# A change to a kernel

A Trainium2 kernel in raw Bass. Each change is traced through the code before it is run; then its result is given, and at the end why.

## The inputs

From the reference program:

~~~python
D_MODEL = 1024
BATCH = 1
SEQ = 512
DEPTH = 2
EPS = 1e-6
NEG_INF = -1e30
FORCED_SCORE = 1e9
NSA_HEADS = 8
NSA_KV_GROUPS = 2
NSA_HEAD_DIM = 64
CMP_BLOCK = 32
CMP_STRIDE = 16
CMP_HIDDEN = 256
SEL_BLOCK = 64
SEL_TOP_N = 16
WINDOW = 512
NSA_Q_BLOCK = 64
MLA_HEADS = 8
MLA_Q_RANK = 256
MLA_KV_RANK = 128
MLA_NOPE_DIM = 64
MLA_ROPE_DIM = 32
MLA_V_DIM = 64
ROPE_THETA = 10000.0
ATTN_Q_BLOCK = 128
REL_BUCKETS = 32
REL_MAX_DIST = 128
CONV_WIDTH = 3
D_FF = 2816
N_EXPERTS = 8
TOP_K = 2
D_FF_EXPERT = 1408
MOE_ROW_BLOCK = 256
NSA_Q_W = NSA_HEADS * NSA_HEAD_DIM
NSA_KV_W = NSA_KV_GROUPS * NSA_HEAD_DIM
NSA_GATE_W = NSA_HEADS * 3
EVEN_IN_SIZES = (NSA_Q_W,) + (NSA_KV_W,) * 6 + (NSA_GATE_W, MLA_Q_RANK, MLA_KV_RANK, MLA_ROPE_DIM)
EVEN_IN_W = sum(EVEN_IN_SIZES)
MIX_OUT_W = NSA_HEADS * NSA_HEAD_DIM + MLA_HEADS * MLA_V_DIM
CHUNK = 64
SSM_WIDTH = D_MODEL // 4
SSM_GROUP = 16
SSM_GROUPS = SSM_WIDTH // SSM_GROUP
SSM_STATE = 64
GMLP_WIDTH = D_MODEL // 4
def setup_inputs(seed=0):
    out = dict(first_inputs(seed))
    for name, value in second_inputs(seed + 1).items():
        if name != "x":
            out[name + "_2"] = value
    return out
def setup_inputs(seed=0):
    import zlib
    import numpy as np
    out = dict(_drawn_inputs(seed))
    spreads = {}
    factors = {'nsa_q_norm': 7.212,
     'nsa_k_norm': 3.805,
     'nsa_cmp_pos': 2.939,
     'mla_cq_norm': 3.705,
     'mla_ckv_norm': 3.895,
     'mla_q_norm': 4.744,
     'mla_k_norm': 5.407,
     'moe_b_router': 3.222,
     'attn_norm_g_2': 3.213,
     'ssm_a_re_2': 64.0,
     'ssm_a_im_2': 38.568,
     'ssm_log_dt_2': 40.048,
     'ssm_b_re_2': 53.88,
     'ssm_b_im_2': 53.64,
     'ssm_c_re_2': 54.096,
     'ssm_c_im_2': 54.704,
     'ssm_b_glu_2': 64.0,
     'gmlp_v_g_2': 8.0,
     'gmlp_b_s_2': 7.371,
     'q_norm_g_2': 8.0,
     'k_norm_g_2': 8.0,
     'lambda_k2_2': 3.829,
     'subln_g_2': 40.933,
     'ffn_norm_g_2': 4.272,
     'conv_b_2': 4.24}
    for name, (base, spread) in spreads.items():
        noise = np.random.default_rng([zlib.crc32(name.encode()), seed]).standard_normal(out[name].shape)
        drawn = base * np.exp(spread * noise) if base else spread * noise
        out[name] = jnp.asarray(drawn.astype(out[name].dtype))
    for name, factor in factors.items():
        out[name] = (out[name] * factor).astype(out[name].dtype)
    return out
~~~

## The kernel

This version passes the check below. Parts that the changes do not touch are left out, as marked.

~~~python
import math
from contextlib import ExitStack
import numpy as np
import concourse.bass as bass
from concourse import mybir
F32 = mybir.dt.float32
F32R = mybir.dt.float32r
I32 = mybir.dt.int32
U32 = mybir.dt.uint32
ALU = mybir.AluOpType
AXIS = mybir.AxisListType
ACT = mybir.ActivationFunctionType
P = 128
T = 512
NT = T // P
D = 1024
KD = D // P
# ... lines 18 to 22 left out
NE, FE = 8, 1408
KE = FE // P
CAP = 160
TAIL = CAP - P
SHARED = 6
VECS = 544
PER_BANK = 512 // CAP
# ... lines 30 to 40 left out
S5_ROUNDS = 2 * L2
# ... lines 42 to 45 left out
UNIT = SLOT // 2
UNITS = 3
# ... lines 48 to 60 left out
def shape_constants():
# ... lines 62 to 64 left out
        at, w = CONST[name]
        a = np.asarray(a, f)
        c[:a.shape[0], at:at + w] = a
    put("ident", np.eye(P))
# ... lines 69 to 73 left out
    for m, start, half in ((rotm, 64, 16), (rotd, 0, 32), (rotd, 64, 32)):
# ... lines 75 to 79 left out
    row, col = np.arange(P)[:, None], np.arange(T)[None, :]
    put("bandm", np.where(row + T - P - col >= 0, 0, -BIG))
    put("bandd", np.where((col - (T - P)) // 64 <= row // 64, 0, -BIG))
# ... lines 83 to 98 left out
    put("iota", np.tile(np.arange(CAP), (P, 1)))
# ... lines 100 to 117 left out
def build(nc, A, out, upto=99):
    ctx = ExitStack()
    with ctx:
        def sb(name, n):
            return ctx.enter_context(nc.sbuf_tensor(name, [P, n], F32))
        x = sb("x", NT * D)[:, :].rearrange("p (t d) -> p t d", t=NT)
        turns = ExitStack()
        x_hi = turns.enter_context(nc.sbuf_tensor("x_hi", [P, KD * T], F32R))[:, :].rearrange("p (k t) -> p k t", k=KD)
        turns.close()
# ... lines 127 to 130 left out
        turns = ExitStack()
        turns.close()
        hid_r = turns.enter_context(nc.sbuf_tensor("hid_parts", [P, 2 * KE * T], F32R))
        x_lo = turns.enter_context(nc.sbuf_tensor("x_lo", [P, KD * T], F32R))[:, :].rearrange("p (k t) -> p k t", k=KD)
        unit_r = turns.enter_context(nc.sbuf_tensor("unit_parts", [P, UNITS * 2 * UNIT], F32R))
        turns.enter_context(nc.sbuf_tensor("between", [P, 25856 - 2 * KE * T - KD * T - UNITS * 2 * UNIT], F32))
# ... lines 137 to 142 stand in the diff
        small = sb("small", 638)
# ... lines 144 to 150 stand in the diff
        heads_dram = nc.dram_tensor("head_parts", (2 * P * HEAD_ROW,), F32R).ap().rearrange(
            "(a p n) -> a p n", a=2, p=P)
        s5_dram = nc.dram_tensor("s5_stream", (L2 * 8 * P * S5_ROW,), F32).ap().rearrange(
            "(l j p n) -> l j p n", l=L2, j=8, p=P)
        def region(base, *dims):
            n = int(np.prod(dims))
            ap = arena[:, base:base + n]
            if len(dims) == 2:
                return ap.rearrange("p (a b) -> p a b", a=dims[0])
            return ap
        def c(name):
            at, w = CONST[name]
            return cst[:, at:at + w]
# ... lines 164 to 174 left out
        otok = region(18688, NT, D)
        SCR = 22784
# ... lines 177 to 187 left out
        xn = region(SCR, 2, D)
        junk = region(SCR + 2 * D, D)
# ... lines 190 to 201 left out
        sg = region(SCR, 2, T)
# ... lines 203 to 207 left out
        hid_hi = hid_r[:, 0:KE * T].rearrange("p (k t) -> p k t", k=KE)
        hid_lo = hid_r[:, KE * T:2 * KE * T].rearrange("p (k t) -> p k t", k=KE)
        unit_buf = unit_r[:, :].rearrange("p (u a n) -> p u a n", u=UNITS, a=2)
        rows_in = region(0, 4, D)
        rows_out = region(4 * D, 2, D)
# ... lines 213 to 223 stand in the diff
        kD = region(5120, 4, T)
        vD = region(7168, NT, T)
        yg = region(17408, 2, T)
# ... lines 227 to 233 left out
        s5_wide = region(15360, 2, D)
# ... lines 235 to 259 left out
        rstd = small_cols(4)
# ... lines 261 to 272 left out
        wtok = small_cols(32)
        wtmp = small_cols(32)
        routed = small_cols(32)
        slot_of = small_cols(32)
# ... lines 277 to 280 left out
        sub_s = small_cols(16)
        sub_l = small_cols(16)
        sub_r = small_cols(16)
# ... lines 284 to 290 stand in the diff
            at, w = S5_AT[name]
            return sp_[:, at:at + w]
        made = {}
        def S(name):
            if name not in made:
                made[name] = ctx.enter_context(nc.semaphore(name))
            return made[name]
# ... lines 298 to 313 left out
        def wait_filled(eng, key):
            eng.wait_ge(*filled_sem(key))
            return bank(key)
        def drained_sem(key):
            return (over_drained if over(key) else bank_drained)[number[key] % BANKS]
        def wait_drained(eng, key):
            eng.wait_ge(drained_sem(key), number[key] // BANKS + 1)
# ... lines 321 to 362 left out
        def group(name, raws, n_rows, width, mean, gains, dst, rot=None, final=None):
            return dict(name=name, raws=raws, rows=n_rows, w=width, mean=mean, gains=gains, dst=dst, rot=rot,
# ... lines 365 to 451 left out
        def _(pe):
            def claim(key):
                n = tiles[over(key)]
                tiles[over(key)] += 1
                assert key not in number, key
                number[key] = n
                if n >= BANKS:
                    pe.wait_ge(drained_sem(key), n // BANKS)
                return psum[n % BANKS]
            def fill(ins, key):
                ins.then_inc(filled_sem(key)[0], 1)
# ... lines 463 to 503 left out
            def tmajor3(stage, s, kh, a_hi, a_lo, W, c0=0, halves=2, ready=None):
                for n in range(halves):
                    ps = [claim(("dn", s, n, t)) for t in range(NT)]
                    for k0 in range(0, kh, 4):
# ... lines 508 to 527 left out
                        if k0 + kn == kh:
                            for u in us:
                                units[u][3] = filled_sem(("dn", s, n, NT - 1))
# ... lines 531 to 635 left out
            def turn_mix(s, src, tiles, first):
# ... lines 637 to 643 left out
                wait_splits(first + NT * ((tiles + 3) // 4))
# ... lines 645 to 674 left out
            pe.wait_ge(S("rows_in"), rows_total)
# ... lines 676 to 689 left out
            def mm1(g):
# ... lines 691 to 765 left out
                elif name[:2] == "mq":
                    h = int(name[2])
                    if h == 0:
# ... lines 769 to 775 left out
                        fill(ins, ("vcr",))
# ... lines 777 to 779 left out
                    ps = claim(key)
# ... lines 781 to 783 left out
                    fill(ins, key)
                    if h == 7:
                        release_by(key)
                elif name[:2] == "mk":
# ... lines 788 to 792 left out
                    ps = claim(key)
                    pe.matmul(ps[0:64, :], mm1.w[:, h * P:h * P + 64], ckvT, start=True, stop=True)
                    fill(pe.matmul(ps[64:96, :], c("ident")[64:96, 64:96], krT[64:96, :], start=True, stop=True), key)
            normed(groups1, "g1", mm1)
            wv = mm1.w[:, 0:D].rearrange("p (h d) -> p h d", h=8)[:, :, 64:128]
            for t in range(NT):
                ps = claim(("vm", t))
                fill(pe.matmul(ps[:, :], ckvT[:, t * P:(t + 1) * P], wv, start=True, stop=True), ("vm", t))
# ... lines 801 to 818 left out
            for j in range(KD):
                us = pair_chunk("od", W[:, D + j * P:D + (j + 1) * P], W[:, 2 * D + j * P:2 * D + (j + 1) * P])
# ... lines 821 to 832 left out
            ps = claim(("router",))
# ... lines 834 to 837 left out
            fill(ins, ("router",))
            release_by(("router",))
            ps = claim(("places",))
# ... lines 841 to 843 left out
                    pe.matmul(ps[:, t * 8:(t + 1) * 8], c("before" if a == t else "mean128"),
                              routed[:, a * 8:(a + 1) * 8], start=a == 0, stop=a == t)
            for t in range(NT):
# ... lines 847 to 862 stand in the diff
                else:
                    wait_drained(pe, ("yt", e, PER_BANK))
                for b, w in ((0, P), (1, TAIL)):
                    ps = claim(("yb", e, half, b))
                    for q in range(4):
                        ins = pe.transpose(ps[0:w, q * P:(q + 1) * P], yT[:, 4 * half + q, b * P:b * P + w],
                                           c("ident"))
                    fill(ins, ("yb", e, half, b))
            def turn_s5(q):
                pe.wait_ge(S("s5_wide_ready"), q + 1)
                for i in range(4):
                    ps = claim(("s5x", q, i))
                    for k in range(4):
# ... lines 876 to 882 stand in the diff
                         (lambda e=e: turn_y(e - 1, 1)) if e else None)
                if e + 1 < NE:
                    gather(e + 1)
                wait_drained(pe, ("up", f"moe{e}", KE - 1, 1))
                for m0 in range(0, KD, PER_BANK):
                    ps = claim(("yt", e, m0))
                    for m in range(m0, min(KD, m0 + PER_BANK)):
                        w = chunk((0, KE, P, A["moe_w_down"][0, e][:, m * P:(m + 1) * P]))
                        for k in range(KE):
                            ins = pe.matmul(ps[:, (m - m0) * CAP:(m - m0 + 1) * CAP], w[:, k * P:(k + 1) * P],
                                            hidE[:, k, :], start=k == 0, stop=k == KE - 1)
                        if m + 1 < min(KD, m0 + PER_BANK):
                            used[0] += 1
                            ins.then_inc(S("rows_used"), 1)
                            chunks[-1][2] = (S("rows_used"), used[0])
                    fill(ins, ("yt", e, m0))
                    release_by(("yt", e, m0))
# ... lines 900 to 906 stand in the diff
                for i in range(BANKS):
                    n = tiles[False] - 1 - i
                    pe.wait_ge(bank_drained[n % BANKS], n // BANKS + 1)
                for e in range(NE):
                    up_pairs(f"over{e}", KE, A["moe_w_gate"][0, e], A["moe_w_up"][0, e])
                    wait_drained(pe, ("up", f"over{e}", KE - 1, 1))
                    tmajor(f"over{e}", KE, lambda k, e=e: hid[:, 11 * (e % 2) + k, :], A["moe_w_down"][0, e])
                for t in range(NT):
                    wait_drained(pe, ("dn", f"over{NE - 1}", 1, t))
            if upto <= 5:
                return
            for l in range(L2):
# ... lines 919 to 926 left out
                ps = claim(("wt", l))
                pe.wait_ge(S("wn_ready"), l + 1)
                for h in range(4):
                    ins = pe.transpose(ps[:, h * P:(h + 1) * P], wn[:, h, :], c("ident"))
                fill(ins, ("wt", l))
# ... lines 932 to 940 left out
                def spatial_gate():
                    wait_drained(pe, ("wt", l))
                    for t in range(NT):
                        ps = claim(("sgu", l, t))
# ... lines 945 to 948 left out
                        fill(ins, ("sgu", l, t))
                def state_in(i):
                    n = 8 * l + i
                    pe.wait_ge(s5_landed[i % S5_BUFS], 32 * (s5_nth(l, i) + 1))
                    for m in range(3):
                        ps = claim(("bu", l, i, m))
                        fill(pe.matmul(ps[:, :], s5_mats[i % S5_BUFS][:, m, :], uT[:, i // 4, :], start=True, stop=True),
                             ("bu", l, i, m))
                def state_out(i):
                    ps = claim(("yp", l, i))
# ... lines 959 to 962 left out
                    fill(ins, ("yp", l, i))
# ... lines 964 to 966 left out
                wait_drained(pe, ("dn", f"vd{l}", 0, NT - 1))
# ... lines 968 to 979 left out
                for m in range(2):
                    ps = claim(("glu", l, m))
# ... lines 982 to 997 left out
        def _(sp):
            for t in range(NT):
                sp.dma_start(x[:, t, :], A["x"][0, t * P:(t + 1) * P, :]).then_inc(x_in[t], 16)
            def load(queue, n, sems):
# ... lines 1002 to 1004 left out
                for part in parts:
                    at, kn, w, src = part[:4]
                    pitch = part[4] if len(part) > 4 else w
# ... lines 1008 to 1014 left out
            def load_s5(l, i0, i1):
                for i in range(i0, i1):
# ... lines 1017 to 1020 left out
                    elif i < S5_BUFS:
# ... lines 1022 to 1029 left out
            for n in range(len(chunks) + 1):
                if n in before_over:
                    sp.wait_ge(S("most_ready"), 1)
                    n_tokens = sp.value_load(most_i[0:1, 0:1], min_val=0, max_val=T)
                    with sp.If(n_tokens > CAP):
# ... lines 1035 to 1038 left out
                        for t in range(NT):
                            wait_drained(sp, ("dn", f"over{NE - 1}", 1, t))
# ... lines 1041 to 1045 left out
            for t in range(NT):
                wait_drained(sp, ("dn", last_down, 1, t))
# ... lines 1048 to 1050 left out
        def _(act):
            n_link = [0]
            def link(ins):
                n_link[0] += 1
                ins.then_inc(S("act_chain"), 1)
                act.wait_ge(S("act_chain"), n_link[0])
            def drain(ins, key):
                ins.then_inc(drained_sem(key), 1)
# ... lines 1059 to 1062 left out
            for dst, src in row_pieces():
                act.dma_start(dst, src).then_inc(S("rows_in"), 16)
# ... lines 1065 to 1067 left out
            def norm_stage(s):
# ... lines 1069 to 1071 left out
                ln_exp_table()
                def scaled(t):
                    act.activation(xn_of(s, t), x[:, t, :], ACT.Copy, scale=rstd[:, t:t + 1])\
# ... lines 1075 to 1083 stand in the diff
                    link(act.activation(junk, x[:, t, :], ACT.Square, accum_out=ssq[:, t:t + 1]))
                    link(act.activation(lnv[:, t:t + 1], ssq[:, t:t + 1], ACT.Ln, scale=1.0 / D, bias=c("eps")))
                    link(act.activation(rstd[:, t:t + 1], lnv[:, t:t + 1], ACT.Exp, scale=-0.5))
# ... lines 1087 to 1095 left out
            def round_tile(dst):
# ... lines 1097 to 1101 left out
                act.activation(dst, src, ACT.Copy).then_inc(S("tile_rounded"), 1)
# ... lines 1103 to 1134 left out
            def attention(stage, first=-2, end=None):
                base, todo = steps[stage]
                for i in range(first, len(todo) if end is None else end):
# ... lines 1138 to 1147 left out
                    if 0 <= i + 1 < len(todo):
# ... lines 1149 to 1156 left out
                        drain(act.activation(pT_buf[0:w, j % 2, 0:kts * P], ps[0:w, 0:kts * P], ACT.Copy), ("T", j))
            def turn_mix(s, tiles, first):
                for t in range(NT):
                    for half in range((tiles + 3) // 4):
                        wait_drained(act, ("mt", s, t, half))
                        n = min(4, tiles - 4 * half)
                        k0 = first + 4 * half
                        round_tile(x_hi[:, k0:k0 + n, t * P:(t + 1) * P])
            norm_stage("ev_mix")
            for h in range(HN):
                for a, w in ((0, 512), (512, REV - 512)):
                    ps = wait_filled(act, ("t5", h, a))
                    drain(act.activation(t5rows[:, h, a:a + w], ps[:, 0:w], ACT.Copy), ("t5", h, a))
# ... lines 1170 to 1172 left out
            def pre1(g):
# ... lines 1174 to 1178 left out
                if g["name"] == "kw":
                    for kv in range(2):
                        for gr in range(2):
# ... lines 1182 to 1184 left out
                            act.activation(z[0:64, :], ps[0:64, :], ACT.Copy)
                            drain(act.activation(z[64:128, 0:T - 1], ps[64:128, 1:T], ACT.Copy), key)
                elif g["name"] == "cq":
                    for t in range(NT):
                        ps = wait_filled(act, ("vs", t))
                        act.activation(vsw[:, t, :], ps[:, 0:256], ACT.Copy)
                        drain(act.activation(gat[:, t * 24:(t + 1) * 24], ps[:, 256:280], ACT.Sigmoid), ("vs", t))
                elif g["name"] == "kc":
                    ps = wait_filled(act, ("kr",))
                    drain(act.activation(krT[64:96, :], ps[64:96, :], ACT.Copy), ("kr",))
# ... lines 1195 to 1199 left out
                elif g["name"] == "mq0":
                    ps = wait_filled(act, ("vcr",))
                    drain(act.activation(vc[0:NC, :], ps[0:NC, 0:P], ACT.Copy), ("vcr",))
            normed(groups1, "g1", pre1)
            for t in range(NT):
                ps = wait_filled(act, ("vm", t))
                drain(act.activation(vm[:, t, :], ps[:, :], ACT.Copy), ("vm", t))
            attention("a1")
            turn_mix("m1", 8, 0)
            if upto <= 2:
                return
# ... lines 1211 to 1217 stand in the diff
                    key = ("up", s, j, 0)
                    if n >= 2:
                        wait_drained(act, pair_keys[n - 2])
# ... lines 1221 to 1228 stand in the diff
                        silu_pairs("ffn1", 1, first=j)
                    if j > KE * half:
                        wait_drained(act, ("up", "ffn1", j - 1, 1))
                        round_tile(hid_hi[:, (j - 1) % KE, :])
# ... lines 1233 to 1239 left out
            for j in range(KD):
# ... lines 1241 to 1244 left out
                drain(act.activation(cs[:, j % 2, :], ps[:, :], ACT.Copy), key)
                if j == 1:
                    act.wait_ge(S("log_dt_in"), 16)
                    act.activation(s5("dt")[0:64], log_dt[0:64, 0:L2 * 16:2], ACT.Exp).then_inc(S("s5_dt"), 1)
                    act.activation(s5("dt")[64:P], log_dt[64:P, 1:L2 * 16:2], ACT.Exp).then_inc(S("s5_dt"), 1)
                if j == 4:
                    act.wait_ge(S("s5_args"), 1)
                    act.activation(s5("r"), s5("redt"), ACT.Exp).then_inc(S("s5_exp"), 1)
                    act.activation(s5("sin"), s5("sarg"), ACT.Sin).then_inc(S("s5_exp"), 1)
                    act.activation(s5("cos"), s5("carg"), ACT.Sin).then_inc(S("s5_exp"), 1)
# ... lines 1255 to 1262 left out
            def gather(e):
                for k0 in range(0, KD, PER_BANK):
                    ps = wait_filled(act, ("xg", e, k0))
                    for k in range(k0, min(KD, k0 + PER_BANK)):
# ... lines 1267 to 1281 stand in the diff
                    key = ("yb", e, half, b)
                    ps = wait_filled(act, key)
                    drain(act.activation(rows_out[0:w, b, cols], ps[0:w, :], ACT.Copy), key)
                for b, w in ((0, P), (1, TAIL)):
                    at = e * CAP + b * P
                    wait_drained(act, ("yb", e, half, b))
                    act.dma_start(results_dram[at:at + w, cols], rows_out[0:w, b, cols])\
                       .then_inc(S(f"rows_out{half}"), 16)
            def turn_s5(q):
                if q:
                    act.wait_ge(S(f"mats_stored{(q - 1) // 2}"), 16 * ((q - 1) % 2 + 1))
                for i in range(4):
                    key = ("s5x", q, i)
                    ps = wait_filled(act, key)
# ... lines 1296 to 1307 stand in the diff
                    n = min(KD, m0 + PER_BANK) - m0
                    ps = wait_filled(act, ("yt", e, m0))
                    drain(act.activation(yT[:, m0:m0 + n, :], ps[:, 0:n * CAP].rearrange("p (k n) -> p k n", k=n),
                                         ACT.Copy), ("yt", e, m0))
# ... lines 1312 to 1320 stand in the diff
                for t in range(NT):
                    wait_drained(act, ("dn", f"over{NE - 1}", 1, t))
            if upto <= 5:
                return
            act.wait_ge(S(f"tabs_stored{L2 - 1}"), 16 * 6)
            for l in range(L2):
                norm_stage(f"at{l}")
                for a in range(2):
                    ps = wait_filled(act, ("u", l, a))
                    drain(act.activation(uT[:, a, :], ps[:, :], ACT.Copy), ("u", l, a))
                for s, dst in ((f"ugv{l}", ugv), (f"vd{l}", vD)):
                    for t in range(NT):
                        key = ("dn", s, 0, t)
                        ps = wait_filled(act, key)
                        drain(act.activation(dst[:, t, :], ps[:, :], ACT.Copy), key)
                ln_exp_table()
                wait_drained(act, ("dn", f"ugv{l}", 0, NT - 1))
                for t in range(NT):
                    link(act.activation(s5("junk"), ugv[:, t, 256:512], ACT.Square, accum_out=ssq[:, t:t + 1]))
                link(act.activation(lnv, ssq, ACT.Ln, scale=1.0 / 256, bias=c("eps")))
                act.activation(s5("rstd"), lnv, ACT.Exp, scale=-0.5).then_inc(S("v_rms"), 1)
                ps = wait_filled(act, ("wt", l))
                drain(act.activation(wT, ps[:, :].rearrange("p (a b) -> p a b", a=4), ACT.Copy), ("wt", l))
# ... lines 1344 to 1372 left out
                for half in range(2):
                    a0, a1 = KE * half, KE * (half + 1)
                    for j in range(a0, a1 + 2):
# ... lines 1376 to 1390 left out
                        if j >= a0 + 2:
                            act.wait_ge(S("gated"), KF * l + j - 1)
                            round_tile(hid_hi[:, (j - 2) % KE, :])
# ... lines 1394 to 1396 left out
        def _(pool):
# ... lines 1398 to 1400 left out
            def split(stage, most=None):
                while split_n[0] < len(units) and units[split_n[0]][0] == stage and most != 0:
# ... lines 1403 to 1413 left out
                    pool.tensor_tensor(lo, raw, hi.bitcast(F32), ALU.subtract).then_inc(S("units_split"), 1)
# ... lines 1415 to 1430 left out
            def part_heads(src, at, w):
# ... lines 1432 to 1438 left out
                pool.tensor_tensor(lo, src, hi.bitcast(F32), ALU.subtract).then_inc(S("heads_split"), 1)
                pool.wait_ge(S("heads_split"), n + 1)
                for a, part in enumerate((hi, lo)):
                    pool.dma_start(heads_dram[a, :, at:at + w], part).then_inc(S(f"head_parts_out{n % 2}"), 16)
# ... lines 1443 to 1486 left out
            for r in range(NE * CAP // P):
# ... lines 1488 to 1493 left out
            def link(ins):
                n_link[0] += 1
                ins.then_inc(S("pool_chain"), 1)
                pool.wait_ge(S("pool_chain"), n_link[0])
            tt = lambda o, a, b, op: link(pool.tensor_tensor(o, a, b, op))
            wait_filled(pool, ("dn", "out_od", 1, NT - 1))
            pool.wait_ge(S("tokens_zero"), 16 * (NE * CAP // P))
            pool.wait_ge(S("rows_chosen"), 1)
            for t in range(NT):
                for a in range(2):
                    i = a * NT + t
                    pool.indirect_dma_start(tokens_dram, bass.IndirectOffsetOnAxis(row_of[:, i:i + 1], 0), xn4[:, t, :],
                                            None, bounds_check=NE * CAP - 1, oob_is_err=False)\
                        .then_inc(S("tokens_out"), 16)
# ... lines 1508 to 1512 left out
                    pool.dma_start(s5_c[:, l, P * m:P * (m + 1)].rearrange("p (a c) -> p a c", a=2),
                                   A[name][l].rearrange("(a g) h p -> (g h) a p", a=2)).then_inc(S("s5_in"), 16)
# ... lines 1515 to 1520 stand in the diff
                    wait_filled(pool, ("s5x", q - 1, 3))
                if q % 2 == 0:
                    bre, bim = b3(s5_b[:, l, 0:P]), b3(s5_b[:, l, P:2 * P])
                    xre, xim, tb = b3(s5("Bx")[:, 0:P]), b3(s5("Bx")[:, P:2 * P]), b3(s5("tb"))
                    fr = s5("fr")[:, 8 * l:8 * l + 8].unsqueeze(2).broadcast_to([P, 8, 16])
                    fi = s5("fi")[:, 8 * l:8 * l + 8].unsqueeze(2).broadcast_to([P, 8, 16])
                    tt(xre, bre, fr, ALU.mult)
                    tt(tb, bim, fi, ALU.mult)
                    tt(xre, xre, tb, ALU.subtract)
                    tt(xim, bre, fi, ALU.mult)
                    tt(tb, bim, fr, ALU.mult)
                    tt(xim, xim, tb, ALU.add)
# ... lines 1533 to 1548 left out
                first, second, third = (s5_turned[:, :, m * P:(m + 1) * P] for m in range(3))
                if q % 2 == 0:
                    tt(third, first, second, ALU.add)
                else:
                    tt(third, second, first, ALU.subtract)
# ... lines 1554 to 1558 left out
            level = lambda name, k: s5(name)[:, 16 * k:16 * k + 16]
            link(pool.tensor_copy(level("wr", 0), s5("cos")))
            link(pool.tensor_copy(level("wi", 0), s5("sin")))
            for k in range(8):
                wr, wi, vr, vi = level("wr", k), level("wi", k), s5("vr"), s5("vi")
                tt(vr, wr, wr, ALU.mult)
                tt(vi, wi, wi, ALU.mult)
                tt(level("wr", k + 1), vr, vi, ALU.subtract)
                tt(vr, wr, wi, ALU.mult)
                link(pool.tensor_scalar(level("wi", k + 1), vr, 2.0, None, ALU.mult))
            for l in range(L2):
                for half in range(2):
# ... lines 1571 to 1575 left out
                    for k in range(9):
                        n = 1 << k
                        wr = level("wr", k)[:, at:at + 4].unsqueeze(2).broadcast_to([P, 4, n])
                        wi = level("wi", k)[:, at:at + 4].unsqueeze(2).broadcast_to([P, 4, n])
                        ta, tb = (tab_tmp[:, a, 0:4 * n].rearrange("p (j n) -> p j n", j=4) for a in range(2))
                        pool.tensor_tensor(ta, tab_sin[:, :, 0:n], wi, ALU.mult)
                        pool.tensor_tensor(tb, tab_sin[:, :, 0:n], wr, ALU.mult)
                        pool.tensor_tensor(tab_cos[:, :, n:2 * n], tab_cos[:, :, 0:n], wr, ALU.mult)
                        tt(tab_sin[:, :, n:2 * n], tab_cos[:, :, 0:n], wi, ALU.mult)
                        pool.tensor_tensor(tab_cos[:, :, n:2 * n], tab_cos[:, :, n:2 * n], ta, ALU.subtract)
                        tt(tab_sin[:, :, n:2 * n], tab_sin[:, :, n:2 * n], tb, ALU.add)
                    tt(tab_dif, tab_sin, tab_cos, ALU.subtract)
                    tt(tab_sum, tab_sin, tab_cos, ALU.add)
                    for m, tab in enumerate((tab_cos, tab_dif, tab_sum)):
                        pool.dma_start(s5_dram[l, 4 * half:4 * half + 4, :, m * T:(m + 1) * T]
# ... lines 1591 to 1599 stand in the diff
                for t in range(NT):
                    i = a * NT + t
                    pool.indirect_dma_start(got[:, i, :], None, results_dram[0:(NE - 1) * CAP, :],
# ... lines 1603 to 1616 stand in the diff
                pool.dma_start(wn, A["gmlp_w_s_2"][l].rearrange("h i j -> i h j")).then_inc(S("gmlp_in"), 16)
                pool.dma_start(vgain, A["gmlp_v_g_2"][l:l + 1, :].broadcast_to([P, 256])).then_inc(S("gmlp_in"), 16)
                for i, name in enumerate(("lambda_q1_2", "lambda_k1_2", "lambda_q2_2", "lambda_k2_2")):
# ... lines 1620 to 1623 left out
                if l == 0:
                    pool.wait_ge(S("results_added"), 2 * NT)
# ... lines 1626 to 1628 left out
                for i in range(-1, 8):
# ... lines 1630 to 1635 left out
                    if i < 7:
                        wait_drained(pool, ("bu", l, i + 1, 0))
                        pool.tensor_tensor(turned[1], turned[0], turned[1], ALU.add).then_inc(S("bu_turned"), 1)
                        pool.tensor_tensor(turned[2], turned[0], turned[2], ALU.subtract).then_inc(S("bu_turned"), 1)
# ... lines 1640 to 1648 left out
        def _(dve):
            n_link = [0]
            def link(ins):
                n_link[0] += 1
                ins.then_inc(S("dve_chain"), 1)
                dve.wait_ge(S("dve_chain"), n_link[0])
            def drain(ins, key):
                ins.then_inc(drained_sem(key), 1)
# ... lines 1657 to 1665 left out
            for name, n, width in (("nsa_q_norm", 1, DH), ("mla_q_norm", 1, QK), ("q_norm_g_2", L2, 64)):
                link(dve.tensor_scalar(vcol(name, 0, n), vcol(name, 0, n), -width ** -0.5, None, ALU.mult))
# ... lines 1668 to 1673 left out
            def rests(keep):
                while len(waiting) > keep:
# ... lines 1676 to 1681 left out
                    dve.tensor_tensor(lo, src, hi.bitcast(F32), ALU.subtract).then_inc(S("tile_split"), 1)
                    dve.wait_ge(S("tile_split"), n + 1)
            def norm_stage(s):
                name, g0 = norm_gain[s]
                for t in range(NT):
                    for half in range(2):
# ... lines 1688 to 1690 left out
                        where = (slice(None), slice(4 * half, 4 * half + 4), slice(t * P, (t + 1) * P))
# ... lines 1692 to 1772 left out
            def add_down(s, weight=None):
                for n in range(2):
                    for t in range(NT):
                        key = ("dn", s, n, t)
                        ps = wait_filled(dve, key)
                        xs = x[:, t, n * 512:(n + 1) * 512]
                        if weight is None:
                            drain(dve.tensor_tensor(xs, ps[:, :], xs, ALU.add), key)
                        else:
                            drain(dve.scalar_tensor_tensor(out=xs, in0=ps[:, :], scalar=weight(t), in1=xs,
                                                           op0=ALU.mult, op1=ALU.add), key)
# ... lines 1784 to 1819 left out
            def gated_pairs(s, n_pairs, at, dst=hid, buf=sg, width=T, after_first=None, split=False, first=0):
                for j in range(first, first + n_pairs):
# ... lines 1822 to 1827 left out
                    drain(dve.tensor_tensor(o, ps[:, 0:width], buf[:, n % 2, :], ALU.mult), key)
# ... lines 1829 to 1856 left out
            def s5_factors():
# ... lines 1858 to 1873 left out
                tt(fi, fi, t1, ALU.subtract)
# ... lines 1875 to 1902 left out
            add_down("out_od")
# ... lines 1904 to 1919 left out
            dve.tensor_tensor(dlt, r3(m8)[:, :, 1], r3(m8)[:, :, 0], ALU.subtract).then_inc(S("top2_ready"), 1)
# ... lines 1921 to 1924 left out
            for a, dst in ((0, wtok), (1, wtmp)):
                idx = i8f3[:, a, :].unsqueeze(2).broadcast_to([P, NT, 8])
                io = c("iota")[:, 0:8].unsqueeze(1).broadcast_to([P, NT, 8])
                link(dve.tensor_tensor(r3(dst), io, idx, ALU.is_equal))
                link(dve.tensor_copy(s5("chosen")[:, 32 * a:32 * a + 32], dst))
# ... lines 1930 to 1935 left out
            link(dve.tensor_tensor(wtok, wtok, wtmp, ALU.add))
            ps = wait_filled(dve, ("places",))
# ... lines 1938 to 1956 stand in the diff
            dve.tensor_copy(most_i[:, :], most).then_inc(S("most_ready"), 1)
            def add_results(i, part, weight):
                t = i % NT
                dve.wait_ge(S(f"got{i}"), 16)
                dve.scalar_tensor_tensor(out=x[:, t, :], in0=part, scalar=weight, in1=x[:, t, :],
                                         op0=ALU.mult, op1=ALU.add).then_inc(S("results_added"), 1)
# ... lines 1963 to 1972 stand in the diff
                dve.wait_ge(S("over_weights"), 1)
                dve.tensor_tensor(wtok, wtok, wtmp, ALU.mult).then_inc(S("over_weights"), 1)
                dve.wait_ge(S("over_weights"), 2)
                pair[0] = 0
                for e in range(NE):
                    gated_pairs(f"over{e}", KE, 11 * (e % 2))
                    add_down(f"over{e}", lambda t, e=e: wtok[:, t * 8 + e:t * 8 + e + 1])
# ... lines 1980 to 1993 left out
            for l in range(L2):
# ... lines 1995 to 2002 left out
                def turn_in(i):
# ... lines 2004 to 2007 left out
                    for part, m, tab in ((0, 2, 0), (1, 1, 1), (2, 0, 2)):
                        key = ("bu", l, i, m)
                        ps = wait_filled(dve, key)
                        drain(dve.tensor_tensor(turned[part], ps[:, :], tabs[:, tab, :], ALU.mult), key)
                def scan(i):
                    n = 8 * l + i
                    rb = s5("r")[:, n:n + 1].broadcast_to([P, T])
# ... lines 2015 to 2033 left out
                tt(lam[:, 4:5], lam[:, 2:3], lam[:, 3:4], ALU.subtract)
# ... lines 2035 to 2038 left out
                for t in range(NT):
                    dve.scalar_tensor_tensor(out=vn[:, t, :], in0=ugv[:, t, 256:512], scalar=s5("rstd")[:, t:t + 1],
# ... lines 2041 to 2130 left out
~~~

## The check

Each version is built for the chip and then run in the instruction-level simulator with its race detector on. The run must end, and the outputs must be finite and agree with the reference within bounds. A version can fail by a data race, a semaphore race, a deadlock, NaN or inf, wrong values, a read of memory that it has not written, or a refusal by the build. The simulator fills memory that was never written with NaN and refuses most reads of bytes that still belong to an earlier tile. The race detector takes semaphore waits and drains, with what follows from them, as order. Queue order serves between TensorE's matmuls and transposes, except in the row-tile case below; on another engine it does not order a compute instruction's write after an earlier compute instruction's read, whatever the distance. It also counts as data races, when nothing orders them, two engines on one PSUM bank and 32-partition quadrant, reads included; two matmuls from different row tiles of one tiling mode into one bank and quadrant; and two Pool instructions in which different Q7 cores both read or both write the same 16 partitions, the cores being counted from each operand's start partition. A wait on an engine's compute instruction covers its earlier compute instructions. Most reads of SBUF or PSUM bytes last written under another tensor's name are refused, padding included.

## Change 1, to the kernel above

~~~diff
--- before.py
+++ after.py
@@ -137,6 +137,11 @@
         whole = turns.enter_context(nc.sbuf_tensor("whole", [P, 2 * T], F32))
         whole = whole[:, :].rearrange("p (a t) -> p a t", a=2)
         turns.close()
+        turns.enter_context(nc.sbuf_tensor("experts", [P, 11264], F32))
+        y_r = turns.enter_context(nc.sbuf_tensor("last_rows", [P, 4 * D], F32R))[:, :]
+        turns.enter_context(nc.sbuf_tensor("between_rows", [P, 25856 - 11264 - 4 * D], F32))
+        slot_r = turns.enter_context(nc.sbuf_tensor("last_slots", [P, 2 * T], F32R))[:, :]
+        turns.close()
         arena = sb("arena", 26880)
         krT = sb("krT", T)
         wT_buf = sb("wT_buf", T)
@@ -144,7 +149,7 @@
         sp_ = sb("s5small", 1324)
         psum = [ctx.enter_context(nc.psum_tensor(f"bank{i}", [P, 512], F32)) for i in range(BANKS)]
         most_i = ctx.enter_context(nc.sbuf_tensor("most_i", [P, 1], I32))
-        row_of = ctx.enter_context(nc.sbuf_tensor("row_of", [P, 3 * NT], I32))
+        row_of = ctx.enter_context(nc.sbuf_tensor("row_of", [P, 2 * NT], I32))
         tokens_dram = nc.dram_tensor("tokens_by_slot", (NE * CAP, D), F32).ap()
         results_dram = nc.dram_tensor("results_by_slot", (NE * CAP, D), F32).ap()
         t5_dram = nc.dram_tensor("t5_skew", (P * HN * REV,), F32).ap()
@@ -213,11 +218,13 @@
         sgE = region(6 * D, 2, CAP)
         zero_rows = region(21504, D)
         got = region(15360, 8, D)
-        got_last = region(11264, NT, D)
+        y_hi, y_lo = (y_r[:, 2 * D * a:2 * D * (a + 1)].rearrange("p (b d) -> p b d", b=2) for a in range(2))
+        slotT = slot_r.rearrange("p (b t) -> p b t", b=2)
         xg = region(6 * D + 640, KD, CAP)
         hidE = region(6 * D + 1920, KE, CAP)
         yT = region(6 * D + 3680, KD, CAP)
         xn4 = region(11264, NT, D)
+        onehot = {0: region(6 * D + 3680, NT, CAP), NE - 1: region(11264, NT, CAP)}
         uT = region(0, 2, T)
         ugv = region(1024, NT, T)
         qD = region(3072, 4, T)
@@ -284,7 +291,7 @@
         S5_AT, at5 = {}, 0
         for name, w in [(v, 16) for v in ("dt", "redt", "th", "r", "sin", "cos", "sarg", "carg", "turns", "t0",
                                           "t1", "nr", "ni", "fr", "fi", "vr", "vi")] + [
-                ("rstd", 4), ("junk", 256), ("Bx", 256), ("tb", 128), ("chosen", 64), ("row", 20), ("wr", 144), ("wi", 144)]:
+                ("rstd", 4), ("junk", 256), ("Bx", 256), ("tb", 128), ("chosen", 64), ("row", 16), ("wr", 144), ("wi", 144)]:
             S5_AT[name] = (at5, w)
             at5 += w
         def s5(name):
@@ -847,16 +854,46 @@
                 ins = pe.matmul(ps[:, 32:40], c("mean128"), routed[:, t * 8:(t + 1) * 8], start=t == 0,
                                 stop=t == NT - 1)
             fill(ins, ("places",))
+            def gather_first():
+                pe.wait_ge(S("onehot_ready"), 1)
+                for k0 in range(0, KD, PER_BANK):
+                    ps = claim(("xg", 0, k0))
+                    for k in range(k0, min(KD, k0 + PER_BANK)):
+                        for t in range(NT):
+                            ins = pe.matmul(ps[:, (k - k0) * CAP:(k - k0 + 1) * CAP], xn4[:, t, k * P:(k + 1) * P],
+                                            onehot[0][:, t, :], start=t == 0, stop=t == NT - 1)
+                    fill(ins, ("xg", 0, k0))
             def gather(e):
-                pe.wait_ge(S(f"rows_in{e % 2}"), 32 * (e // 2 + 1))
-                for k0 in range(0, KD, PER_BANK):
-                    ps = claim(("xg", e, k0))
-                    for k in range(k0, min(KD, k0 + PER_BANK)):
-                        for b, w in ((0, P), (1, TAIL)):
-                            at = (k - k0) * CAP + b * P
-                            ins = pe.transpose(ps[:, at:at + w], rows_in[0:w, 2 * (e % 2) + b, k * P:(k + 1) * P],
-                                               c("ident")[0:w, 0:w])
-                    fill(ins, ("xg", e, k0))
+                pe.wait_ge(S(f"rows_in{e % 2}"), 32 * ((e - 1) // 2 + 1))
+                ps = [claim(("xg", e, k0)) for k0 in range(0, KD, PER_BANK)]
+                for b, w in ((0, P), (1, TAIL)):
+                    for k in range(KD):
+                        at = k % PER_BANK * CAP + b * P
+                        ins = pe.transpose(ps[k // PER_BANK][:, at:at + w],
+                                           rows_in[0:w, 2 * (e % 2) + b, k * P:(k + 1) * P], c("ident")[0:w, 0:w])
+                        if b and (k % PER_BANK == PER_BANK - 1 or k == KD - 1):
+                            fill(ins, ("xg", e, k // PER_BANK * PER_BANK))
+            def turn_slots():
+                pe.wait_ge(S("onehot_ready"), 2)
+                for b, w in ((0, P), (1, TAIL)):
+                    ps = claim(("oh", b))
+                    for t in range(NT):
+                        ins = pe.transpose(ps[0:w, t * P:(t + 1) * P], onehot[NE - 1][:, t, b * P:b * P + w], c("ident"))
+                    fill(ins, ("oh", b))
+            def scatter_last():
+                pe.wait_ge(S("tails_clear"), 3)
+                for n in range(2):
+                    for b in range(2):
+                        wait_drained(pe, ("yb", NE - 1, n, b))
+                    for t in range(NT):
+                        key = ("dn", f"moe{NE - 1}", n, t)
+                        ps = claim(key)
+                        for b in range(2):
+                            for part in (y_hi, y_lo):
+                                ins = pe.matmul(ps[:, :], slotT[:, b, t * P:(t + 1) * P],
+                                                part[:, b, n * 512:(n + 1) * 512],
+                                                start=b == 0 and part is y_hi, stop=b == 1 and part is y_lo)
+                        fill(ins, key)
             def turn_y(e, half):
                 if half:
                     wait_drained(pe, ("yt", e, 2 * PER_BANK))
@@ -876,7 +913,7 @@
                         ins = pe.transpose(ps[:, k * P:(k + 1) * P],
                                            s5_wide[:, i // 2, (i % 2) * T + k * P:(i % 2) * T + (k + 1) * P], c("ident"))
                     fill(ins, ("s5x", q, i))
-            gather(0)
+            gather_first()
             for e in range(NE):
                 wait_drained(pe, ("xg", e, 2 * PER_BANK))
                 up_pairs(f"moe{e}", KE, A["moe_w_gate"][0, e], A["moe_w_up"][0, e], xg, CAP,
@@ -900,7 +937,10 @@
                 turn_y(e, 0)
                 if e < S5_ROUNDS:
                     turn_s5(e)
+                elif e == S5_ROUNDS:
+                    turn_slots()
             turn_y(NE - 1, 1)
+            scatter_last()
             before_over.append(len(chunks))
             n_tokens = pe.value_load(most_i[0:1, 0:1], min_val=0, max_val=T)
             with pe.If(n_tokens > CAP):
@@ -1075,9 +1115,7 @@
                        .then_inc(S("xn_scaled"), 1)
                 ahead = NT if s == "od_ffn" else 2
                 for t in range(NT):
-                    if s == "at0":
-                        act.wait_ge(S("results_added"), 2 * NT + t + 1)
-                    elif i:
+                    if i:
                         wait_drained(act, ("dn", norm_after[s], 1, t))
                     else:
                         act.wait_ge(x_in[t], 16)
@@ -1211,7 +1249,7 @@
             norm_stage("ev_ffn")
             pair = [0]
             pair_keys = []
-            def silu_pairs(s, n_pairs, buf=sg, width=T, after_first=None, first=0):
+            def silu_pairs(s, n_pairs, buf=sg, width=T, between=None, at=0, first=0):
                 for j in range(first, first + n_pairs):
                     n = pair[0]
                     pair[0] += 1
@@ -1221,8 +1259,8 @@
                     pair_keys.append(("up", s, j, 1))
                     ps = wait_filled(act, key)
                     drain(act.activation(buf[:, n % 2, :], ps[:, 0:width], ACT.Silu), key)
-                    if j == 0 and after_first:
-                        after_first()
+                    if j == at and between:
+                        between()
             for half in range(2):
                 for j in range(KE * half, KE * (half + 1) + 1):
                     if j < KE * (half + 1):
@@ -1267,15 +1305,26 @@
                         ins = act.activation(xg[:, k, :], ps[:, (k - k0) * CAP:(k - k0 + 1) * CAP], ACT.Copy,
                                              scale=vcol("od_ffn_norm", k))
                     drain(ins, ("xg", e, k0))
-                if e + 2 < NE:
+                if 0 < e < NE - 2:
                     load_rows(e + 2)
             def load_rows(e):
                 for b, w in ((0, P), (1, TAIL)):
                     at = e * CAP + b * P
                     act.dma_start(rows_in[0:w, 2 * (e % 2) + b, :], tokens_dram[at:at + w, :])\
                        .then_inc(S(f"rows_in{e % 2}"), 16)
+            def load_first_rows():
+                act.wait_ge(S("tokens_out"), 16 * 2 * NT)
+                load_rows(1)
+                load_rows(2)
             def turn_y(e, half):
                 cols = slice(half * 512, (half + 1) * 512)
+                if e == NE - 1:
+                    for b, w in ((0, P), (1, TAIL)):
+                        if b:
+                            act.wait_ge(S("tails_clear"), 3)
+                        ps = wait_filled(act, ("yb", e, half, b))
+                        act.activation(y_hi[0:w, b, cols], ps[0:w, :], ACT.Copy).then_inc(S("y_rounded"), 1)
+                    return
                 if e:
                     act.wait_ge(S(f"rows_out{half}"), 32 * e)
                 for b, w in ((0, P), (1, TAIL)):
@@ -1296,12 +1345,9 @@
                     drain(act.activation(s5_turned[:, 4 * (i % 2):4 * (i % 2) + 4, (i // 2) * P:(i // 2 + 1) * P],
                                          ps[:, :].rearrange("p (a b) -> p a b", a=4), ACT.Copy,
                                          scale=-1.0 if q % 2 else 1.0), key)
-            act.wait_ge(S("tokens_out"), 16 * 2 * NT)
-            load_rows(0)
-            load_rows(1)
             gather(0)
             for e in range(NE):
-                silu_pairs(f"moe{e}", KE, sgE, CAP, (lambda e=e: turn_y(e - 1, 1)) if e else None)
+                silu_pairs(f"moe{e}", KE, sgE, CAP, (lambda e=e: turn_y(e - 1, 1)) if e else load_first_rows, 0 if e else 6)
                 if e + 1 < NE:
                     gather(e + 1)
                 for m0 in range(0, KD, PER_BANK):
@@ -1312,9 +1358,17 @@
                 turn_y(e, 0)
                 if e < S5_ROUNDS:
                     turn_s5(e)
+                elif e == S5_ROUNDS:
+                    for b, w in ((0, P), (1, TAIL)):
+                        ps = wait_filled(act, ("oh", b))
+                        if b:
+                            act.wait_ge(S("tails_clear"), 3)
+                        drain(act.activation(slotT[0:w, b, :], ps[0:w, :], ACT.Copy), ("oh", b))
             turn_y(NE - 1, 1)
             n_tokens = act.value_load(most_i[0:1, 0:1], min_val=0, max_val=T)
             with act.If(n_tokens > CAP):
+                for t in range(NT):
+                    wait_drained(act, ("dn", f"moe{NE - 1}", 1, t))
                 pair[0], pair_keys[:] = 0, []
                 for e in range(NE):
                     silu_pairs(f"over{e}", KE)
@@ -1515,6 +1569,9 @@
             pool.wait_ge(S("s5_in"), 16 * 4 * L2)
             pool.wait_ge(S("s5_factors"), 1)
             b3 = lambda ap: ap.rearrange("p (j c) -> p j c", j=8)
+            pool.wait_ge(S("tokens_out"), 16 * 2 * NT)
+            for tail in (slotT, y_hi, y_lo):
+                pool.memset(tail[:, 1, :].bitcast(F32), 0.0).then_inc(S("tails_clear"), 1)
             for q in range(S5_ROUNDS):
                 l = q // 2
                 if q:
@@ -1591,9 +1648,7 @@
                                        .rearrange("j p n -> p j n"), tab).then_inc(S(f"tabs_stored{l}"), 16)
             pool.wait_ge(S(f"tabs_stored{L2 - 1}"), 16 * 6)
             pool.memset(got, 0.0).then_inc(S("got_clear"), 1)
-            pool.wait_ge(S("tokens_out"), 16 * 2 * NT)
-            pool.memset(got_last, 0.0).then_inc(S("got_clear"), 1)
-            pool.wait_ge(S("got_clear"), 2)
+            pool.wait_ge(S("got_clear"), 1)
             for half in range(2):
                 pool.wait_ge(S(f"rows_out{half}"), 32 * (NE - 1))
             for a in range(2):
@@ -1603,14 +1658,6 @@
                                             bass.IndirectOffsetOnAxis(row_of[:, i:i + 1], 0),
                                             bounds_check=(NE - 1) * CAP - 1, oob_is_err=False)\
                         .then_inc(S(f"got{i}"), 16)
-            for half in range(2):
-                pool.wait_ge(S(f"rows_out{half}"), 32 * NE)
-            for t in range(NT):
-                i = 2 * NT + t
-                pool.indirect_dma_start(got_last[:, t, :], None, results_dram,
-                                        bass.IndirectOffsetOnAxis(row_of[:, i:i + 1], 0),
-                                        bounds_check=NE * CAP - 1, oob_is_err=False)\
-                    .then_inc(S(f"got{i}"), 16)
             if upto <= 5:
                 return
             for l in range(L2):
@@ -1938,19 +1985,20 @@
             link(dve.tensor_scalar(slot_of, ps[:, 0:32], float(P), 1.0, ALU.mult, ALU.add))
             link(dve.tensor_tensor(slot_of, slot_of, routed, ALU.mult))
             link(dve.tensor_scalar(slot_of, slot_of, -1.0, None, ALU.add))
+            def mark_slots(e):
+                for t in range(NT):
+                    ins = dve.tensor_scalar(onehot[e][:, t, :], c("iota"), slot_of[:, t * 8 + e:t * 8 + e + 1], None,
+                                            ALU.is_equal)
+                ins.then_inc(S("onehot_ready"), 1)
+            mark_slots(0)
             chosen = s5("chosen").rearrange("p (a n) -> p a n", a=2)
-            row, late, last = s5("row")[:, 0:8], s5("row")[:, 8:16], s5("row")[:, 16:20]
+            row, late = s5("row")[:, 0:8], s5("row")[:, 8:16]
             link(dve.tensor_tensor(chosen, chosen, slot_of.unsqueeze(1).broadcast_to([P, 2, 32]), ALU.mult))
             link(dve.tensor_reduce(out=row, in_=chosen.rearrange("p a (t e) -> p (a t) e", e=8), op=ALU.add, axis=AXIS.X))
             link(dve.tensor_scalar(late, row, float(CAP), float(NE * CAP), ALU.is_ge, ALU.mult))
             link(dve.tensor_tensor(row, row, late, ALU.add))
             link(dve.scalar_tensor_tensor(out=row, in0=i8f, scalar=float(CAP), in1=row, op0=ALU.mult, op1=ALU.add))
-            dve.tensor_copy(row_of[:, 0:2 * NT], row).then_inc(S("rows_chosen"), 1)
-            slot_last = slot_of.rearrange("p (t e) -> p t e", e=8)[:, :, NE - 1]
-            link(dve.tensor_scalar(last, slot_last, 0.0, float(NE * CAP), ALU.is_lt, ALU.mult))
-            link(dve.tensor_tensor(last, last, slot_last, ALU.add))
-            link(dve.tensor_scalar(last, last, float((NE - 1) * CAP), None, ALU.add))
-            dve.tensor_copy(row_of[:, 2 * NT:3 * NT], last).then_inc(S("rows_chosen"), 1)
+            dve.tensor_copy(row_of[:, :], row).then_inc(S("rows_chosen"), 1)
             link(dve.max(m8[:, 0:8], ps[:, 32:40]))
             drain(dve.tensor_scalar(most, m8[:, 0:1], float(P), None, ALU.mult), ("places",))
             wait_drained(dve, ("places",))
@@ -1963,10 +2011,22 @@
                 dve.wait_ge(S("results_added"), i + 1)
             for e in range(NE):
                 gated_pairs(f"moe{e}", KE, 0, hidE, sgE, CAP)
+                if e == 0:
+                    dve.wait_ge(S("tokens_out"), 16 * 2 * NT)
+                    mark_slots(NE - 1)
             for i in range(2 * NT):
                 add_results(i, got[:, i, :], w12[:, i:i + 1])
-            for t in range(NT):
-                add_results(2 * NT + t, got_last[:, t, :], wtok[:, t * 8 + NE - 1:t * 8 + NE])
+            for half in range(2):
+                for b, w in ((0, P), (1, TAIL)):
+                    key = ("yb", NE - 1, half, b)
+                    cols = slice(half * 512, (half + 1) * 512)
+                    ps = wait_filled(dve, key)
+                    dve.wait_ge(S("y_rounded"), 2 * half + b + 1)
+                    if b:
+                        dve.wait_ge(S("tails_clear"), 3)
+                    drain(dve.tensor_tensor(y_lo[0:w, b, cols], ps[0:w, :], y_hi[0:w, b, cols].bitcast(F32), ALU.subtract),
+                          key)
+            add_down(f"moe{NE - 1}", lambda t: wtok[:, t * 8 + NE - 1:t * 8 + NE])
             n_tokens = dve.value_load(most_i[0:1, 0:1], min_val=0, max_val=T)
             with dve.If(n_tokens > CAP):
                 dve.tensor_scalar(wtmp, slot_of, float(CAP), None, ALU.is_ge).then_inc(S("over_weights"), 1)
~~~

### Trace

**Step 1. Hunks in order.**
- Overlays on the arena: `last_rows` (F32R) and `last_slots` (F32R).
- `row_of` shrinks from 12 to 8 columns.
- `got_last` goes; `y_hi`, `y_lo`, `slotT` and `onehot` arrive.
- The `s5small` field `row` shrinks from 20 to 16.
- PE: `gather_first`, a reordered `gather`, `turn_slots`, `scatter_last`, and their calls.
- ACT: the `at0` norm waits on bank drains; `silu_pairs` takes `between, at`; `load_first_rows`; `turn_y` branches for e = 7; `slotT` copies; waits are added inside the If.
- Pool: a `tokens_out` wait and three tail memsets with `tails_clear`; the last gather is removed.
- DVE: `mark_slots`, the `y_lo` subtraction, and `add_down("moe7")`.

**Step 2. Addresses.** The filler `experts` covers columns 0 to 11264. `last_rows` covers 11264 to 15360. `between_rows` has 25856 − 11264 − 4096 = 10496 columns and ends at 25856. `last_slots` ends at 26880, the size of the arena. Within `last_rows`, `y_hi` b=0 is 11264–12288, `y_hi` b=1 is 12288–13312, `y_lo` b=0 is 13312–14336, and `y_lo` b=1 is 14336–15360. `xn4 = region(11264, NT, D)` covers exactly the same 4096 columns. So `y_hi` b=1 is `xn4[:, 1, :]` and `y_lo` b=1 is `xn4[:, 3, :]`. `got` starts at 15360, so it is disjoint.

**Step 3. Row loads.** `load_first_rows` runs in ACT's moe0 pair loop after j = 6 and loads e = 1 and e = 2. Later loads run for e = 1..5 and bring in 3..7. `gather(1)` waits for `rows_in1` ≥ 32 and `gather(2)` for `rows_in0` ≥ 32. `gather(7)` waits for 32·(3+1) = 128 on `rows_in1`, which receives loads 1, 3, 5 and 7. The counts match. Each reload follows `wait_filled` of the gather that read the same half. In the reordered `gather`, the fills come at b = 1 for k = 2, 5 and 7 with keys 0, 3 and 6, assuming `PER_BANK` = 512 // 160 = 3. This agrees with the consumers.

**Step 4. `onehot[0]`.** It sits at 6144+3680 = 9824 and spans 640 columns, under `yT`. PE waits `onehot_ready` ≥ 1, incremented on the last of four DVE instructions. ACT writes `yT` only after `wait_filled(act, ("yt", 0, m0))`, and that fill follows `gather_first` on PE. Closed.

**Step 5. Does `mark_slots(NE - 1)` overwrite `xn4` too early?** It writes 11264–11904. DVE has by then finished `gated_pairs("moe0")`, whose inputs are PE fills issued after `gather_first`, so those PE reads are covered. `tokens_out` ≥ 128 covers the eight indirect DMAs, which read `xn4` as well. Both of these readers are accounted for.

**Step 6. Do Pool's tail memsets have the same cover?** The lines are:
`pool.wait_ge(S("tokens_out"), 16 * 2 * NT)`
`for tail in (slotT, y_hi, y_lo): pool.memset(tail[:, 1, :].bitcast(F32), 0.0)`.
The second and third write `xn4[:, 1, :]` and `xn4[:, 3, :]`. In the printed lines there are two kinds of reader: the indirect DMAs, covered by `tokens_out`, and PE in `gather_first`, which for every k reads `xn4[:, t, k*P:(k+1)*P]` for t = 0..3. PE starts on `onehot_ready` ≥ 1.

**Step 7. Can another Pool wait close this?** The chain behind `tokens_out` is DVE `rows_chosen`, then Pool's indirect DMAs, then their completion. DVE signals `onehot_ready` and then computes the rows; between them are links on its own chain and no wait for anything PE issues in or after `gather_first`. `("dn", "out_od", 1, NT - 1)` is an earlier PE fill. `s5_in` counts DMA loads into `s5_b` and `s5_c`. The `s5_factors` increment is not printed. DVE's printed stretch from `mark_slots(0)` through the moe0 pairs contains no call of `s5_factors`, though, and its definition stands before `add_down("out_od")`. A few Pool lines before the `s5_c` loads are left out; they sit inside the set-up of those loads. The first printed Pool wait on later PE work is `wait_filled(pool, ("s5x", q - 1, 3))` for q ≥ 1, after the memsets. No printed line orders PE's reads before Pool's writes.

**Step 8. Is the overlap also a matter of timing?** PE's 8·4 matmuls may well finish while eight indirect DMAs are in flight. That is not order: the Trainium skill's overview states that the engines run in parallel and synchronize only through semaphores. The detector needs a semaphore path. This is a write after read between Pool and PE on columns 12288–13312 and 14336–15360, on all partitions.

**Step 9. `slotT` and `onehot[7]`.** PE reads `onehot[7]` in `turn_slots` after `onehot_ready` ≥ 2. ACT writes `slotT[0:32, 1]` after `tails_clear` ≥ 3, so the zero rows stay below it. ACT writes `y_hi` b=0 over `onehot[7]` after `("yb", 7, 0, 0)`, a PE fill behind `turn_slots`. Ordered. Columns 25856–26880 also belong to `whole`, whose users are left out.

**Step 10. The last expert's rows.** ACT rounds into `y_hi` and increments `y_rounded`; DVE waits 2·half+b+1, giving 1 to 4. DVE reads the same `yb` bank only after ACT's read, so there is no bank conflict. DVE drains the bank, and `scatter_last` waits for both b of each half, which covers `y_hi` and `y_lo`. Tail rows 32..127 are zero in both operands, and PE waits `tails_clear` ≥ 3. F32R meets F32R in those matmuls. `slotT` is ready too: DVE's wait for `y_rounded` covers ACT's earlier copies, and its drain passes that on to PE.

**Step 11. Could it deadlock?** DVE drains `yb` of e = 7 only after the eight `add_results`, whose gathers need `rows_out{half}` ≥ 32·7. ACT issues the last of these in the moe7 pair loop, before PE needs DVE's drains. There is no cycle. The removed `results_added` waits for `at0` give way to a `norm_after` entry that is left out.

**Step 12. Weighing.** The arithmetic, the row counts and the last expert's path hold. One access pair is unordered on every schedule: PE's reads of `xn4` in `gather_first` and Pool's memsets of the `y_hi` and `y_lo` tails. It is met early in the expert stage. The remaining doubt is a hidden Pool wait or a hidden builder rule. The forecast is a data race.

Verdict before the run: it fails with a data race (chance of passing: 12 in 100).

### Result

The version failed with a data race.

~~~text
RaceCondition: Single-core race (core 0)
WRITE(last_rows) without proper synchronization with prior op READ(arena) which is PE instruction #3883, but this WRITE is only synchronized with PE instructions through #3865.
Prior Instruction I-5051 :  PE Matmult out=[dt.float32@bank6_set+160:[[512, 128], [1, 160]]] in=[dt.float32@arena_set+9984:[[26880, 128], [1, 160]], dt.float32@arena_set+12800:[[26880, 128], [1, 128]]] start_tensor_calc=False stop_tensor_calc=False tile_size=(128, 128) tile_position=(0, 0) 
Current Instruction I-22218 :  PL Memset out=[dt.float32@last_rows_set+1024:[[4096, 128], [1, 1024]]] mode=Const constant=0  update:S[tails_clear]++1
~~~

## Trying a fix

Steps 6 and 7 found this fault. The WRITE at `last_rows` +1024 is Pool's memset of `y_hi` b=1, arena 12288–13312. The READ at arena +12800 is `gather_first`'s `xn4` t=1, k=4. That read is PE #3883, while Pool is ordered only through #3865. Pool needs PE's last gather fill.

~~~diff
--- before.py
+++ after.py
@@ -1571,4 +1571,5 @@
             b3 = lambda ap: ap.rearrange("p (j c) -> p j c", j=8)
             pool.wait_ge(S("tokens_out"), 16 * 2 * NT)
+            wait_filled(pool, ("xg", 0, 2 * PER_BANK))
             for tail in (slotT, y_hi, y_lo):
                 pool.memset(tail[:, 1, :].bitcast(F32), 0.0).then_inc(S("tails_clear"), 1)
~~~

Key ("xg", 0, 6) is filled by the last matmul of `gather_first`, so the wait covers all its reads of `xn4`, and `tokens_out` still covers the DMAs. The `y_lo` tail is protected by the same wait. That fill needs `onehot_ready` and older banks, none of which depends on the memsets, so no cycle appears. The remaining risk is a later fault that this race hid, likely in left-out users of the overlaid columns or in the new `at0` waits. Chance of passing: 72 in 100.

The patched version passed the check.

The pass confirms that waiting for the last fill of `gather_first` orders its reads of `xn4` before the `y_hi` and `y_lo` memsets; the patched version was not run on a chip. It cures the fault and keeps the change. It gives up the overlap of `gather_first` with Pool's memsets and the state rounds behind them. The `slotT` memset touches no column of `xn4` and is delayed as well.

## Why change 1 failed

The deciding rule is the check's: engines are ordered by semaphore waits and drains, with what follows from them, and a wait on an engine's compute instruction covers its earlier compute instructions. Before the change, `gather(0)` read `rows_in`, and Pool's memset of `got_last` over `xn4` had only the DMA reads of the expert stage to wait for.

A chip is exposed too: the Trainium skill's architecture overview calls unsynchronized access to the same memory a real hazard. An early memset would zero token values before expert 0 gathers them.

The trace in hindsight. The forecast was right. Step 6 decided it by asking whether Pool's memsets had the cover that step 5 found for DVE, and step 7 found no printed wait that supplies it. Step 7 leaned on left-out lines: where `s5_factors` is incremented, and some Pool lines. The message settles that doubt, since Pool's order on PE ended before the read. Step 9 left the users of `whole` open, and step 11 left the `norm_after` entry for `at0` open. The patched version's pass shows that neither fails this check.

To carry over. When a new buffer is laid over an old one, list every engine and DMA that still reads the old bytes, and find for each a wait or an explicit drain, or what follows from them, that orders its reads before the first write; a wait for the DMAs that read them does not by itself cover matmuls reading the same bytes.
